# A change to a kernel

A Trainium2 kernel in raw Bass. Each change is traced through the code before it is run; then its result is given, and at the end why.

## The inputs

From the reference program:

~~~python
D_MODEL = 1024
BATCH = 1
SEQ = 512
DEPTH = 2
PLE_DIM = 256
HEAD_DIM = 64
SB_WIDTH = D_MODEL // 4
SB_HEADS = SB_WIDTH // HEAD_DIM
MLA_WIDTH = D_MODEL // 2
MLA_HEADS = MLA_WIDTH // HEAD_DIM
MLA_NOPE_DIM = 64
MLA_ROPE_DIM = 32
MLA_V_DIM = HEAD_DIM
MLA_Q_RANK = 384
MLA_KV_RANK = 256
CONV_WIDTH = D_MODEL // 4
CONV_K = 3
MIX_WIDTH = SB_WIDTH + MLA_WIDTH + CONV_WIDTH
IN_SIZES = (SB_WIDTH, SB_WIDTH, SB_WIDTH,
            MLA_Q_RANK, MLA_KV_RANK, MLA_ROPE_DIM,
            CONV_WIDTH, CONV_WIDTH, CONV_WIDTH)
IN_WIDTH = sum(IN_SIZES)
D_FF = 2816
Q_BLOCK = 128
ROPE_BASE = 10000.0
EPS = 1e-6
NEG_INF = -1e30
N_HEADS_A = 12
N_KV_A = 4
IDX_HEADS = 8
IDX_DIM = 64
IDX_ROPE_DIM = 32
TOPK_MAX = 256
DIL_PATTERNS = ((128, 1), (512, 4), (2048, 16))
HEADS_PER_DIL = 4
N_MEM_HEADS = 4
MEM_TOKENS = 256
D_FF_2 = ((8 * D_MODEL // 3 + 255) // 256) * 256
BLK = 128
ROPE_THETA = 10000.0
NEG = -1e30
A_IN = sum(A_SIZES)
B_IN = sum(B_SIZES)
def setup_inputs(seed=0):
    out = dict(first_inputs(seed))
    for name, value in second_inputs(seed + 1).items():
        if name != "x":
            out[name + "_2"] = value
    return out
def setup_inputs(seed=0):
    import zlib
    import numpy as np
    out = dict(_drawn_inputs(seed))
    spreads = {}
    factors = {'g_mla_q': 6.565,
     'g_mla_kv': 4.512,
     'g_ple_pre': 3.488,
     'l0_norm_mix_2': 7.922,
     'l0_norm_mem_2': 8.0,
     'l0_norm_ffn_2': 7.766,
     'l1_norm_mix_2': 8.0,
     'l1_norm_mem_2': 22.373,
     'l1_norm_ffn_2': 21.551}
    for name, (base, spread) in spreads.items():
        noise = np.random.default_rng([zlib.crc32(name.encode()), seed]).standard_normal(out[name].shape)
        drawn = base * np.exp(spread * noise) if base else spread * noise
        out[name] = __import__('jax').numpy.asarray(drawn.astype(out[name].dtype))
    for name, factor in factors.items():
        out[name] = (out[name] * factor).astype(out[name].dtype)
    return out
~~~

## The kernel

This version passes the check below. Parts that the changes do not touch are left out, as marked.

~~~python
from contextlib import ExitStack, contextmanager
from dataclasses import dataclass
import numpy as np
import concourse.bass as bass
from concourse import mybir
P = 128
D, S, DEPTH = 1024, 512, 2
KD = D // P
QB = S // P
PLE = 256
HD = 64
FF = 2816
KF = FF // P
# ... lines 14 to 26 left out
TILES = 8
# ... lines 28 to 31 left out
HALF = S // 2
HALF_K = KD // 2
EARLY_M = 4
EARLY_PIECES = 12
UP_PIECES, DOWN_PIECES = 2 * PLAIN, EARLY_PIECES + 3 * (KD - EARLY_M)
FFN_PIECES = UP_PIECES + DOWN_PIECES
FFNS = 2 * DEPTH + 2
RING = 4
# ... lines 40 to 46 left out
W_FFN0, W_MIX1, W_FFN1, W_FINAL, W_MEM0, W_MEM1, W_FIRST = range(0, 56, 8)
W_INV = 56
NW = W_INV + 3
C_ID, C_TRI, C_ONEN, C_PMLA, C_PFULL, C_PIDX = range(0, 6 * P, P)
# ... lines 51 to 57 left out
LOG_EXP = "natural_log_exp_and_others"
# ... lines 59 to 76 left out
    def full(self, s, k=1):
        self.items[s.name] = self.items.get(s.name, 0) + k
        return self._value(s) + self.credit.get(s.name, 0)
# ... lines 80 to 98 left out
def program(nc, A, trips):
# ... lines 100 to 106 left out
    def sb(name, shape, dt=F32, offset=None):
        n = int(np.prod(shape[1:])) * (2 if dt == BF16 else 4)
        o = region(-(-n // 32) * 32) if offset is None else offset
        return nc.alloc_sbuf_tensor_at(name, list(shape), dt, offset=o)
    KB, LINE = 1024, 128
    X = sb("X", [P, KD, S])
    HHo, HLo = region(16 * KB), region(16 * KB)
    HH = sb("HH", [P, KD, S], F32R, offset=HHo)
    HL = sb("HL", [P, KD, S], F32R, offset=HLo)
    slot_at = [region(8 * KB) for _ in range(RING)]
    RS = sb("RS", [P, S])
    RYo = region(2 * KB)
    RY = sb("RY", [P, S], offset=RYo)
    YSS = sb("YSS", [P, S])
# ... lines 121 to 128 left out
    Y = sb("Y", [P, KD, S], offset=Yo)
# ... lines 130 to 133 left out
    VALL = sb("VALL", [P, DEPTH * NV + NW])
# ... lines 135 to 146 left out
    raw = [sb(f"raw{j}", [P, TILES * P], offset=o) for j, o in enumerate(slot_at)]
    WL = [sb(f"WL{j}", [P, TILES * P], F32R, offset=o) for j, o in enumerate(slot_at)]
    WH = [sb(f"WH{j}", [P, TILES * P], F32R, offset=o + 4 * KB) for j, o in enumerate(slot_at)]
    HID = sb("HID", [P, KF, S], offset=ar)
    HIDL = sb("HIDL", [P, KF, S], F32R, offset=ar)
# ... lines 152 to 170 left out
    VT = sb("VT", [P, 3, QB, 4 * HD], offset=ar + 76 * KB)
# ... lines 172 to 177 left out
    XM = sb("XM", [P, 2, QB, 2 * 4 * QB], offset=ar + 44 * KB + 1856)
# ... lines 179 to 181 left out
    OL = {"dil": sb("OLb", [P, KD // 2, S], F32R, offset=ar + 64 * KB), "mla": HL}
    OL["dsa"] = sb("OLa", [P, KD, S], F32R, offset=ar + 24 * KB)
    OH["mem_dil"], OL["mem_dil"] = OH["dil"], OL["dil"]
    PH = sb("PH", [P, 2, S], F32R, offset=HHo + 12 * KB)
    PL = sb("PL", [P, 2, S], F32R, offset=HLo + 12 * KB)
    PRAW = sb("PRAW", [P, 2, S], offset=HLo + 8 * KB)
# ... lines 188 to 193 stand in the diff
    SBE = [sb("SBE0", [P, 2, S], offset=SQo), sb("SBE1", [P, 2, S], offset=ar + 52 * KB)]
    SBL = sb("SBL", [P, 2, 10 * P], offset=Yo)
    SBW = sb("SBW", [P, 2, 10 * P], offset=HHo + 4 * KB)
    POSI = sb("POSI", [P, S], I32, offset=HLo)
    POSF = sb("POSF", [P, S], offset=HLo + 2 * KB)
    ARG = sb("ARG", [P, 2, S], offset=HLo + 4 * KB)
    newF = sb("newF", [P, 2, S], offset=HHo)
# ... lines 201 to 207 stand in the diff
        return ctx.enter_context(nc.semaphore(name))
    landed = [sem(f"w_landed{j}") for j in range(RING + 4)]
    a_in, c_in, b_in, a2_in, d_in, ac_in = map(sem, ("a_in", "c_in", "b_in", "a2_in", "d_in", "ac_in"))
    sum_ready, part_hi, part_lo, part_used = map(sem, ("sum_ready", "part_hi", "part_lo", "part_used"))
    seeded, left_read, quad_scaled, quad_silu, quad_done = map(sem, ("seeded", "left_read", "quad_scaled", "quad_silu", "quad_done"))
# ... lines 213 to 219 stand in the diff
    vec_in, cf_in, consts_in = sem("vec_in"), sem("cf_in"), sem("consts_in")
    consts_ok = sem("consts_ok")
    dve_step = sem("dve_step")
    act_step = sem("act_step")
    x_ready, x_held = sem("x_ready"), sem("x_held")
    hh_ready, hl_ready = sem("hh_ready"), sem("hl_ready")
    sq_ready, sq_used = sem("sq_ready"), sem("sq_used", 2)
    xs_ready, xsum_ready = sem("xs_ready"), sem("xsum_ready")
    xms_ready = sem("xms_ready")
    rs_ready, ry_ready = sem("rs_ready"), sem("ry_ready")
    ysq_ready, yss_step, out_free = sem("ysq_ready"), sem("yss_step"), sem("out_free", 2)
    ms_ready = sem("ms_ready")
    half_out, half_sq, half_ms, half_ry = map(sem, ("half_out", "half_sq", "half_ms", "half_ry"))
# ... lines 233 to 239 stand in the diff
    sbo_ready = sem("sbo_ready")
    cv_ready = sem("cv_ready")
# ... lines 242 to 247 left out
    s_ready, nm_ready, p_exp, p_norm, pt_ready, pv_done = map(sem, ("s_ready", "nm_ready", "p_exp", "p_norm", "pt_ready", "pv_done"))
    pt_done = sem("pt_done", 2)
    part_done = sem("part_done")
    lg_ready, lr_ready, lr_used = sem("lg_ready"), sem("lr_ready"), sem("lr_used", 4)
# ... lines 252 to 258 stand in the diff
    pos_in, tab_saved = sem("pos_in"), sem("tab_saved")
    tab_arg, tab_ok = sem("tab_arg"), sem("tab_ok")
    out_done = sem("out_done")
    saved = {k: nc.dram_tensor(f"table_{k}", (P, 2, S), F32, kind="Internal").ap() for k in "FI"}
    ident, tri, onen = cf[:, C_ID:C_ID + P], cf[:, C_TRI:C_TRI + P], cf[:, C_ONEN:C_ONEN + P]
    W_AT = DEPTH * NV
    w_col = lambda c: VALL[:, W_AT + c:W_AT + c + 1]
# ... lines 266 to 336 left out
    def heads_out(t, bank, which, group):
        end, size, c, b = out_groups(which)[group]
        if b is None:
            return t[which][:, c], bank
        return t[which][:, c:c + 3, b * P:(b + 1) * P], bank[:, 0:3 * P].rearrange("p (c n) -> p c n", c=3)
    def ended_group(which, pairs_done):
        ends = [g[0] for g in out_groups(which)]
# ... lines 344 to 350 stand in the diff
        return (PA, PB)[(pair + (which == "mla")) % 2]
    def score_bank(which, i):
# ... lines 353 to 386 left out
        if which in ("mem_dsa", "mem_dil"):
# ... lines 388 to 393 left out
    PART_SLOTS = (8, 0, 1, 9, 2, 10, 3)
# ... lines 395 to 426 left out
    def _(sp):
        n = Counts(sp, credit, trips)
        turn = 0
        def load(j, lag, into=landed):
            v = n.room(piece_used)
            sp.wait_ge(piece_used, v + (AHEAD - lag))
            sp.dma_start(raw[j][:], A["w"][bass.ds(v - 1, 1)].rearrange("a p n -> p (a n)")).then_inc(into[j], 16)
        def ring(pieces, lag=RING):
            nonlocal turn
            for _ in range(pieces):
                load(turn % RING, lag)
                turn += 1
        def rounds(pieces):
            with n.loop(pieces // RING):
                ring(RING)
        def border():
            ring(RING)
            load(RING, RING + 1)
            load(RING + 1, RING + 2)
# ... lines 446 to 456 stand in the diff
                load(SPARE, 3)
                used = (2, 3, 5)
            else:
                ring(RING + 2)
# ... lines 461 to 463 left out
            plain = n.now(piece_used) - UP_PIECES
            a, c, b, a2 = (raw[slots[i]][:] for i in (0, 1, 3, 4))
            v = n.room(pair_index)
            sp.wait_ge(piece_used, plain + used[0])
            part(a, v, 0, a_in)
            sp.wait_ge(piece_used, plain + used[1])
            part(c, v, 1, c_in)
            sp.wait_ge(piece_used, plain + used[2])
# ... lines 472 to 474 left out
            with n.loop(PAIRS - 1):
                v = n.room(pair_index)
                sp.wait_ge(part_used, n.full(part_used))
                part(a, v, 0, a_in)
                sp.wait_ge(part_lo, n.full(part_lo, 4))
                n.full(part_lo, PRODUCTS - 4)
                part(DX, v, 2, d_in)
                sp.wait_ge(part_used, n.full(part_used))
                part(c, v, 1, c_in)
                sp.wait_ge(part_used, n.full(part_used, 2))
                part(b, v, 3, b_in)
                sp.wait_ge(part_used, n.full(part_used))
# ... lines 487 to 489 left out
            turn = 0
            for j, products in enumerate((2, 1, 2, 2)):
                sp.wait_ge(part_used, n.full(part_used, products))
                sp.nop(nofuse=True)
                load(j, RING, down_in)
# ... lines 495 to 502 stand in the diff
            rounds(KD)
            ffn()
# ... lines 505 to 508 left out
        ffn(False)
        rounds(IN_DIL + 4 + KD // 2)
        ffn(False)
        for k in range(KD):
            sp.wait_ge(yb_ready, DEPTH * KD + k + 1)
            sp.dma_start(A["out"][k], Y[:, k]).then_inc(out_done, 16)
        sp.wait_ge(out_done, 16 * KD)
    @block.gpsimd
    def _(pool):
        n = Counts(pool, credit, trips)
        pool.memset(zero[:], 0.0).then_inc(w_hi, 1)
        pool.wait_ge(w_hi, n.full(w_hi))
        turn = 0
        def split(j, tiles):
            w = tiles * P
            pool.wait_ge(landed[j], n.full(landed[j], 16))
            pool.tensor_tensor(WH[j][:, 0:w], raw[j][:, 0:w], zero[:, 0:1].broadcast_to([P, w]), ALU.subtract).then_inc(w_hi, 1)
            pool.wait_ge(w_hi, n.full(w_hi))
            pool.tensor_tensor(WL[j][:, 0:w], raw[j][:, 0:w], WH[j][:, 0:w], ALU.subtract).then_inc(w_split, 1)
        def ring(pieces, tiles=TILES):
            nonlocal turn
            for _ in range(pieces):
                split(turn % RING, tiles)
                turn += 1
# ... lines 533 to 535 left out
        def border():
            ring(RING)
            pool.wait_ge(hl_ready, n.full(hl_ready, 6))
# ... lines 539 to 541 left out
        def add_to(slot, v, j, s):
            pool.dma_start(raw[slot][:], A["ws"][bass.ds((v - 1) * 4 + j, 1)].rearrange("a p n -> p (a n)"), accum_op=ALU.add).then_inc(s, 16)
        def sums(slots, first):
# ... lines 545 to 547 left out
            pool.tensor_tensor(raw[slots[1]][:], raw[slots[1]][:], DX, ALU.add).then_inc(sum_ready, 1)
            pool.wait_ge(sum_ready, n.full(sum_ready))
            if not first:
                pool.wait_ge(part_used, n.full(part_used, 3))
            pool.wait_ge(a_in, n.full(a_in, 16))
            pool.tensor_tensor(raw[slots[2]][:], raw[slots[1]][:], raw[slots[0]][:], ALU.add).then_inc(sum_ready, 1)
            pool.wait_ge(sum_ready, n.full(sum_ready))
            if not first:
                pool.wait_ge(part_used, n.full(part_used, 3))
                n.full(part_used)
            pool.wait_ge(b_in, n.full(b_in, 16))
            pool.tensor_tensor(raw[slots[5]][:], raw[slots[2]][:], raw[slots[3]][:], ALU.add).then_inc(sum_ready, 1)
            n.full(sum_ready)
# ... lines 561 to 571 stand in the diff
                split(SPARE + 1, TILES)
                split(RING - 1, TILES)
                split(SPARE, TILES)
                pool.wait_ge(piece_used, n.full(piece_used, 4))
                n.full(piece_used, FFN_PIECES - 4)
            else:
                n.full(hl_ready, KD)
                ring(RING + 2)
                split(SPARE, TILES)
                split(SPARE + 1, TILES)
                pool.wait_ge(piece_used, n.full(piece_used, 6))
                n.full(piece_used, FFN_PIECES - 6)
            sums(slots, True)
            with n.loop(PAIRS - 1):
# ... lines 586 to 593 stand in the diff
            rounds(KD)
            n.full(piece_used, IN_A + MH + KD)
            ffn()
            n.full(piece_used, 2 + KD)
            ring(RING)
            split(RING, TILES)
            split(RING + 1, TILES)
            n.full(hl_ready, KD)
            ring(RING)
        border()
        rounds(12)
        pool.wait_ge(ch_ready, n.now(ch_ready) + DEPTH * (KQ + KKV) + KD)
        for half in (slice(0, 4), slice(4, 8)):
            pool.tensor_tensor(NL[:, half], NRAW[:, half], NH[:, half], ALU.subtract).then_inc(cl_ready, 4)
# ... lines 608 to 620 left out
    def _(pe):
        n = Counts(pe, credit, trips)
        pe.sem_inc(piece_used, AHEAD)
        taken = 0
        def next_slot():
            nonlocal taken
            taken += 1
            return (taken - 1) % RING
        def piece(slot, out, hi, lo, tiles, start=True, stop=True, cols=(0, P), first_tile=0, done=piece_used):
            for t in range(tiles):
# ... lines 631 to 633 left out
                mm = pe.matmul(out, WH[slot][:, w], lo[:, t], start=False, stop=stop and t == tiles - 1)
            if done is not None:
                mm.then_inc(done, 1)
        def chunk_high(slot, out, k, skip=False):
            w = slice(k * P, (k + 1) * P)
            pe.matmul(out, WH[slot][:, w], HH[:, k], start=k == 0, stop=False, skip_group_check=skip)
            pe.matmul(out, WL[slot][:, w], HH[:, k], start=False, stop=False, skip_group_check=skip)
        def chunk_low(slot, out, k, skip=False):
            mm = pe.matmul(out, WH[slot][:, k * P:(k + 1) * P], HL[:, k], start=False, stop=k == KD - 1, skip_group_check=skip)
            if k == KD - 1:
                mm.then_inc(piece_used, 1)
# ... lines 645 to 648 left out
        def first_four(outs, fill=0):
# ... lines 650 to 672 left out
        def first_four_by_halves(outs):
# ... lines 674 to 706 left out
            for k in range(2, KD):
                pe.wait_ge(hh_ready, n.full(hh_ready))
# ... lines 709 to 712 left out
                pe.wait_ge(hl_ready, n.full(hl_ready))
# ... lines 714 to 717 left out
        def first_two_by_chunk(outs):
            two = [(next_slot(), out) for out in outs]
            pe.wait_ge(w_split, n.full(w_split, 2))
            for k in range(KD):
                pe.wait_ge(hh_ready, n.full(hh_ready))
                for slot, out in two:
                    chunk_high(slot, out, k)
                pe.wait_ge(hl_ready, n.full(hl_ready))
                for slot, out in two:
                    chunk_low(slot, out, k)
        def whole(out, slot=None):
            slot = next_slot() if slot is None else slot
            pe.wait_ge(w_split, n.full(w_split))
            piece(slot, out, HH, HL, KD)
        def whole_around_mean_square(out, slot):
            pe.wait_ge(w_split, n.full(w_split))
# ... lines 734 to 753 stand in the diff
                pe.wait_ge(part_lo, n.full(part_lo, 2 if i == 3 else 1))
            slot = slots[i]
            for half in range(2):
                o = out[:, tokens_of(half)]
                for k in range(HALF_K):
                    w = slice((half * HALF_K + k) * P, (half * HALF_K + k + 1) * P)
                    pe.matmul(o, WH[slot][:, w], hi[:, k], start=start and half == 0 and k == 0, stop=False, skip_group_check=True)
                    pe.matmul(o, WL[slot][:, w], hi[:, k], start=False, stop=False, skip_group_check=True)
                    mm = pe.matmul(o, WH[slot][:, w], lo[:, k], start=False, stop=half == 1 and k == HALF_K - 1, skip_group_check=True)
            mm.then_inc(part_used, 1)
        def pair(p, slots, first=False):
            def sums_split():
                if first:
# ... lines 767 to 784 left out
        def ffn(normed=True, first=False, after_heads=False, by_halves=False):
            nonlocal taken
            slots = PART_SLOTS
            assert taken % RING == 0
            if normed:
                outs = (gate_bank(0), up_bank(0), gate_bank(1), up_bank(1))
                if first:
                    first_by_piece(outs)
                elif after_heads:
                    first_four_by_halves(outs)
                else:
                    first_four(outs, BORDER_FILL)
# ... lines 797 to 801 left out
                if first:
                    keep_clock(MS_Y, S)
                elif after_heads:
# ... lines 805 to 811 stand in the diff
                    whole(up_bank(m))
                pe.wait_ge(gu_free, n.room(gu_free))
# ... lines 814 to 817 left out
            pair(0, slots, first=True)
            pe.wait_ge(gu_free, n.room(gu_free))
            pair(1, slots)
            with n.loop((PAIRS - 3) // 2):
                for p in range(2):
                    pe.wait_ge(quad_done, n.full(quad_done, 4))
                    pair(p, slots)
# ... lines 825 to 829 left out
            for ks in EARLY_K:
                pe.wait_ge(down_lo, n.full(down_lo))
                slot = next_slot()
                for j, k in enumerate(ks):
                    pe.wait_ge(hid_ready, hid + k + 1)
                    for m in range(EARLY_M):
# ... lines 836 to 838 left out
                        mm = pe.matmul(down_bank(m), WH[slot][:, w], HIDL[:, k], start=False, stop=k == KF - 1)
                mm.then_inc(piece_used, 1)
            pe.wait_ge(quad_done, n.full(quad_done, 4))
            for m in range(KD):
# ... lines 843 to 847 left out
                for q, tiles in enumerate(DOWN):
                    pe.wait_ge(down_lo, n.full(down_lo))
                    if by_halves and m == KD - 1:
                        slot, hi, lo = next_slot(), HIDH[:, 8 * q:], HIDL[:, 8 * q:]
                        mm = half_piece(slot, 0, hi, lo, range(tiles), q == 0, q == 2)
                        if q == 2:
                            mm.then_inc(half_out, 1)
                        mm = half_piece(slot, 1, hi, lo, range(tiles), q == 0, q == 2, q == 2)
# ... lines 856 to 860 left out
        def half_piece(slot, half, hi, lo, order, start=True, stop=True, mean_square=False, late={}):
            out, tokens = LAST[half], tokens_of(half)
            for i, t in enumerate(order):
# ... lines 864 to 870 left out
                mm = pe.matmul(out, WH[slot][:, w], lo[:, t, tokens], start=False, stop=stop and i == len(order) - 1)
# ... lines 872 to 972 left out
        def stick_breaking_and_latent_heads():
# ... lines 974 to 986 left out
            def r(i):
                c, b, x = SB_UNITS[i]
                pe.wait_ge(zsp_ready, n.full(zsp_ready))
                for k in range(b, QB):
                    o = sb_bank(i)[:, (k - b) * P:]
                    at = slice(sb_at(k), sb_at(k) + sb_w(k))
                    mm = pe.matmul(o, tri if k == b else onen, SBL[:, x, at], start=False, stop=k == QB - 1, skip_group_check=True)
                mm.then_inc(e_ready, 1)
            def pv(c):
                pe.wait_ge(w_ready, w_base + 2 * QB * (c + 1))
                pe.wait_ge(vt_done, n.now(vt_done))
                for b in range(QB):
                    for x in range(2):
                        h = 2 * c + x
                        mm = pe.matmul(PD[64 * x:64 * x + 64, c, b * P:S], VT[:, 0, b, h * HD:(h + 1) * HD],
# ... lines 1002 to 1052 left out
        def turn(which):
# ... lines 1054 to 1056 left out
        def rotate(ropes, first=0):
# ... lines 1058 to 1060 left out
        def dil_scores():
# ... lines 1062 to 1065 left out
            for j, (c, b) in enumerate(DIL_PAIRS):
# ... lines 1067 to 1077 left out
                for x in range(2):
                    pe.matmul(dil_bank(j, x)[:, dil_first(b):2 * P], identb[:], mb[:, M_BAND + dil_first(b):M_CAUSAL + P],
                              start=False, stop=True, skip_group_check=True)
                    mm = pe.matmul(dil_bank(j, x)[:, 2 * P:S], identb[:], mb[:, M_CAUSAL:M_DIL16 + P],
# ... lines 1082 to 1085 left out
        def dil_exchange():
            pe.wait_ge(xm_ready, n.full(xm_ready))
            for layout, at in ((0, E_TO_STEP), (1, E_TO_BLOCK)):
                mm = pe.matmul(MS_X[:, layout * P:(layout + 1) * P], exch[:, at:at + P], XM[:, layout].rearrange("p r n -> p (r n)"),
                               start=layout == 0, stop=layout == 1, skip_group_check=True)
            mm.then_inc(x_got, 1)
        def dil_weigh():
            base, out_base = n.now(pt_done), n.now(ol_ready)
            turns, weighed = 0, 0
            for j in range(len(DIL_PAIRS) + 2):
# ... lines 1096 to 1104 left out
                if j >= 2:
# ... lines 1106 to 1111 left out
                    for i in sorted(range(len(blocks)), key=lambda i: (blocks[i][1], blocks[i][0])):
# ... lines 1113 to 1115 left out
                        mm = pe.matmul(PD[64 * x:64 * x + 64, c, cols], v, PRT["dil"][:, at:at + P], start=b == 0 and k == 1,
# ... lines 1117 to 1120 left out
        def attend(which, last_sums=None):
# ... lines 1122 to 1127 left out
            def scores(j):
# ... lines 1129 to 1139 left out
                for s in range(last + 1):
                    for x, (h, q, segs, values, cols) in enumerate(pairs[j]):
                        qa, key, mask, at_mask, at_key, w = (q, *segs[s]) if q is not None else segs[s]
                        mm = pe.matmul(score_bank(which, 2 * j + x)[:, at_key:at_key + w], qa, key, start=s == 0,
                                       stop=s == last and mask is None, skip_group_check=True)
                for x, (h, q, segs, values, cols) in enumerate(pairs[j]):
                    for seg in segs:
                        mask, at_mask = seg[-4], seg[-3]
                        if mask is not None:
                            mm = pe.matmul(score_bank(which, 2 * j + x)[:, at_mask:at_mask + mask.shape[-1]], identb[:], mask,
# ... lines 1150 to 1163 left out
            def weigh(j):
# ... lines 1165 to 1174 left out
                for b in range(blocks):
                    for x, (h, q, segs, values, cols) in enumerate(pairs[j]):
                        o = PD[64 * x:64 * x + 64, group % 2, cols]
                        mm = pe.matmul(o, values[b], turned(which, j, x * blocks + b), start=b == 0, stop=b == blocks - 1,
# ... lines 1179 to 1197 left out
        def heads_piece(which, slot, out, first_tile=0, done=piece_used):
            order, late = OUT_ORDER[which]
            for i, t in enumerate(order):
# ... lines 1201 to 1205 left out
                mm = pe.matmul(out, WH[slot][:, w], OL[which][:, t], start=False, stop=t == order[-1])
            mm.then_inc(done, 1)
        def out_projection(which, normed=True):
# ... lines 1209 to 1239 left out
        def project_dsa():
# ... lines 1241 to 1288 left out
                if p - INDEX < 8:
                    rotate_chunk(p - INDEX)
# ... lines 1291 to 1297 stand in the diff
            ropes = rope_list("dil")
            for p in range(4, IN_DIL):
# ... lines 1300 to 1305 left out
        def memory_heads():
            pe.wait_ge(ch_ready, n.full(ch_ready, KD))
            pe.wait_ge(cl_ready, n.full(cl_ready, KD))
            for c in range(4):
                pe.wait_ge(pj_done, n.room(pj_done))
                pe.wait_ge(w_split, n.full(w_split))
                piece(next_slot(), PA[:, c % 2, 0:MEM], NH, NL, KD)
        for layer in range(DEPTH):
# ... lines 1314 to 1326 left out
        for kind in ("dsa", "dil"):
# ... lines 1328 to 1341 left out
            else:
                pe.wait_ge(pt_done, n.now(pt_done))
                for m in range(KD):
                    output_room(False)
                    if m % 2 == 0:
                        pe.wait_ge(w_split, n.full(w_split))
# ... lines 1348 to 1354 stand in the diff
        def load(dst, src, s):
            act.dma_start(dst, src).then_inc(s, 16)
# ... lines 1357 to 1363 stand in the diff
        def tables_for(what):
            act.nop(nofuse=True)
            if what == LOG_EXP:
                act.preload_act_table_set(what)
            else:
                act.preload_act_table(what)
        def rstd(src, out, size, ready, extra=0.0, w=S):
            act.activation(out[:, 0:w], src[:, 0:w], ACT.Ln, scale=-1.0 / size, bias=epsc[:, 0:1]).then_inc(act_step, 1)
            act.wait_ge(act_step, n.full(act_step))
            act.activation(out[:, 0:w], out[:, 0:w], ACT.Exp, scale=-0.5, bias=0.0 if not extra else lnsc[:, 0:1]).then_inc(ready, 1)
        def embed(m):
            done = piece_used if m % 4 == 3 else part_done
            act.wait_ge(done, n.full(done))
            act.activation(PROJ[:, m], em_bank(m), ACT.Copy).then_inc(em_done, 1)
        def full(k, gain):
            act.activation(BF[:, k], X[:, k], ACT.Copy, scale=gain(k)).then_inc(bf_ready, 1)
        def pre_norm(gain, embedding=False, plain=False, before_ffn=False, down_high=None):
            for k in range(KD):
                if down_high is not None and k in DOWN_AHEAD:
                    down_high(DOWN_AHEAD[k])
                act.wait_ge(x_ready, n.full(x_ready))
                if gain is not None:
# ... lines 1386 to 1398 stand in the diff
            for k in range(KD):
                if k % 2 == 0:
                    act.wait_ge(x_in[k // 2], 16)
                if k >= 4:
                    act.wait_ge(hl_ready, k - 3)
                act.activation(x_bank(k), X[:, k], ACT.Copy).then_inc(x_held, 1)
                act.activation(HH[:, k], X[:, k], ACT.Copy, scale=gain(k)).then_inc(hh_ready, 1)
            for k in range(KD):
                act.activation(Y[:, k], X[:, k], ACT.Square).then_inc(xs_ready, 1)
            for k in range(KD):
                full(k, gain)
            act.wait_ge(xms_ready, n.full(xms_ready))
            rstd(MS_X, RS, D, rs_ready)
        def residual_by_halves(gain, pieces, before_ffn=False):
            first, second = tokens_of(0), tokens_of(1)
            def high_half(k, tokens, s):
                act.activation(HH[:, k, tokens], X[:, k, tokens], ACT.Copy, scale=gain(k)).then_inc(s, 1)
            def square(k):
                act.activation(Y[:, k], X[:, k], ACT.Square).then_inc(xs_ready, 1)
# ... lines 1418 to 1421 left out
            act.activation(SQ[:, 1, second], LAST[1], ACT.Square).then_inc(ysq_ready, 1)
# ... lines 1423 to 1444 left out
        def residual(gain, embedding=False, before_ffn=False):
# ... lines 1446 to 1458 left out
        def ffn(normed=True, layer=None):
            tables_for(ACT.Silu)
            slots = PART_SLOTS
# ... lines 1462 to 1671 left out
        def attend(which):
# ... lines 1673 to 1685 left out
            def copy_turned(j):
                nonlocal turns
                slots = turned_slots(which)
                if j >= slots:
                    act.wait_ge(pv_done, used_base + j - slots + 1)
                if which == "mla" and j == 1:
                    act.wait_ge(ol_ready, low_base + 4)
                for g, m in groups(pair_blocks(pairs[j])):
                    at = j % slots * 2 * S + g * P
                    act.wait_ge(pt_ready, n.full(pt_ready))
                    act.activation(PRT[which][:, at:at + m * P], PC[:, turns % 2, 0:m * P], ACT.Copy).then_inc(pt_done, 1)
                    turns += 1
            for j in range(len(pairs) + late + weighed_late):
# ... lines 1699 to 1707 left out
                group = ended_group(which, finished)
                if group is not None:
                    act.wait_ge(pv_done, used_base + finished)
# ... lines 1711 to 1716 stand in the diff
        for at_layer[0] in range(DEPTH):
            ffn()
            residual_by_halves(lambda k: v_col(V_PRE_MIX + k), 3)
            n.full(piece_used, IN_A)
            act.wait_ge(pj_done, n.full(pj_done, 6))
            squares([PROJ[:, C_CQ + c] for c in range(KQ)], MS_Y, QR, RY, extra=1.0)
            squares([PROJ[:, C_CQ + KQ + c] for c in range(KKV)], MS_X, KVR, YSS)
            for c in range(KQ + KKV):
                act.activation(CH[:, c], PROJ[:, C_CQ + c], ACT.Copy, scale=v_col(V_MQ + c)).then_inc(ch_ready, 1)
# ... lines 1726 to 1736 left out
            for m in range(KD + 1):
# ... lines 1738 to 1741 left out
                if m > 0:
                    act.wait_ge(yb_ready, n.full(yb_ready))
# ... lines 1744 to 1750 left out
        for kind in ("dsa", "dil"):
# ... lines 1752 to 1759 left out
            def memory_high(k):
                gain = w_col((W_MEM0 if kind == "dsa" else W_MEM1) + k)
# ... lines 1762 to 1793 left out
    def _(dve):
# ... lines 1795 to 1827 left out
        def residual_by_halves(post, gain, scratch):
# ... lines 1829 to 1860 left out
            for k in range(2, KD):
# ... lines 1862 to 1869 left out
                dve.tensor_tensor(X[:, k], X[:, k], scratch, ALU.add).then_inc(x_ready, 1)
# ... lines 1871 to 1873 left out
            low_part(KD - 1, gain)
            add_pair_of_squares(6, 2)
            dve.wait_ge(dve_step, n.now(dve_step))
            dve.tensor_tensor(Y[:, 0], Y[:, 0], Y[:, 1], ALU.add).then_inc(xsum_ready, 1)
        def add_pair_of_squares(at, more):
            dve.wait_ge(xs_ready, n.full(xs_ready, more))
            dve.wait_ge(dve_step, n.now(dve_step))
            dve.tensor_tensor(Y[:, 0:2], Y[:, 0:2], Y[:, at:at + 2], ALU.add).then_inc(dve_step, 1)
            n.full(dve_step)
        def sum_squares():
            dve.wait_ge(xs_ready, n.full(xs_ready, KD))
            step(dve.tensor_tensor(Y[:, 0:4], Y[:, 0:4], Y[:, 4:8], ALU.add))
            step(dve.tensor_tensor(Y[:, 0:2], Y[:, 0:2], Y[:, 2:4], ALU.add))
# ... lines 1887 to 1899 stand in the diff
                    ins.then_inc(xsum_ready, 1)
            def low_and_square(k):
                if gain is not None:
                    low_part(k, gain)
                sum_square(k)
            for m in range(KD):
                if down_low is not None and m in DOWN_AHEAD:
                    down_low(DOWN_AHEAD[m])
                if early_bank is not None and m < EARLY_M:
# ... lines 1909 to 1915 left out
                dve.tensor_tensor(X[:, m], X[:, m], bank, ALU.add).then_inc(x_ready, 1)
# ... lines 1917 to 1920 left out
        def add_squares(m):
            dve.wait_ge(ysq_ready, n.full(ysq_ready, 2 if m == 1 else 1))
            dve.tensor_tensor(YSS[:], SQ[:, 0] if m == 1 else YSS[:], SQ[:, m % 2], ALU.add).then_inc(yss_step, 1)
            dve.wait_ge(yss_step, n.full(yss_step))
        def ffn(normed=True, embedding=False):
            dve.wait_ge(rs_ready, n.full(rs_ready))
            slots = PART_SLOTS
# ... lines 1928 to 1958 left out
            def scale(bank, half, sign):
                by = RS[:, tokens_of(half)].unsqueeze(1).broadcast_to([P, 2, HALF])
# ... lines 1961 to 2129 left out
        def low_of(src, c, which="mla"):
# ... lines 2131 to 2151 left out
        def turn(ropes, bank=None, first=0):
# ... lines 2153 to 2164 left out
        def attend(which, steps=None):
# ... lines 2166 to 2318 left out
        def selection_steps(count):
            nonlocal selected
            for _ in range(min(count, len(SELECTION) - selected)):
                selection_step(*SELECTION[selected])
                selected += 1
        def angle(inv, tab, t):
            x, y = ARG[:, 0], ARG[:, 1]
            quarter, shift = ((0.25, np.pi / 2), (0.0, 0.0))[t]
            step(dve.tensor_scalar(x, POSF[:], w_col(W_INV + inv), None, ALU.mult))
            step(dve.tensor_scalar(y, x, 1.0 / TWO_PI, quarter, ALU.mult, ALU.add))
            step(dve.tensor_scalar(y, y, ROUND, None, ALU.add))
            step(dve.tensor_scalar(y, y, ROUND, None, ALU.subtract))
            for part in (PI_A, PI_B, PI_C):
                step(dve.scalar_tensor_tensor(out=x, in0=y, scalar=-part, in1=x, op0=ALU.mult, op1=ALU.add))
# ... lines 2333 to 2339 stand in the diff
            dve.wait_ge(hh_ready, n.full(hh_ready))
            dve.scalar_tensor_tensor(out=HL[:, k], in0=x_bank(k), scalar=w_col(W_FIRST + k), in1=HH[:, k],
                                     op0=ALU.mult, op1=ALU.subtract).then_inc(hl_ready, 1)
            n.full(hl_ready)
# ... lines 2344 to 2351 left out
        for layer in range(DEPTH):
# ... lines 2353 to 2389 left out
        for kind in ("dsa", "dil"):
# ... lines 2391 to 2430 left out
            else:
# ... lines 2432 to 2441 left out
                for p in range(8, IN_DIL):
                    take(kind, p)
                    g, c = p // 6, p % 6
                    if g < 3 and c >= 4:
                        turn(ropes[4 * g + 2 * (c - 4):4 * g + 2 * (c - 4) + 2])
# ... lines 2447 to 2453 left out
                dil_rest()
            plain_residual((1, 1) if kind == "dsa" else (0, 1), lambda k: w_col((W_FFN0 if kind == "dsa" else W_FFN1) + k))
# ... lines 2456 to 2464 stand in the diff
    cf[k, C_ID + k] = 1
    cf[:, C_TRI:C_TRI + P] = -(k[:, None] >= k[None, :]).astype(np.float32)
    cf[:, C_ONEN:C_ONEN + P] = -1
    inv = np.zeros((P, 3), np.float32)
    for col, (c, starts, half) in enumerate(((C_PMLA, (0, 32, 64, 96), ROPE // 2), (C_PFULL, (0, 64), HD // 2), (C_PIDX, (0, 64), 16))):
# ... lines 2470 to 2489 left out
def weight_stream(a):
# ... lines 2491 to 2500 left out
    def ffn(gate, up, down):
        nonlocal ffns
        for m in range(PLAIN):
            put(tiles(gate, m))
            put(tiles(up, m))
        for p in range(PAIRS):
            m = PLAIN + p
            for j, (block, k) in enumerate(((m, 0), (m + PAIRS, 0), (m + PAIRS, HALF_K), (m, HALF_K))):
                for half, w in enumerate((gate, up)):
                    pairs[ffns, p, j, :, half * HALF_K:(half + 1) * HALF_K] = tiles(w, block)[:, k:k + HALF_K]
        ffns += 1
        early = [tiles(down, m) for m in range(EARLY_M)]
        for ks in [(0,)] + [(k, k + 1) for k in range(1, KF - 1, 2)] + [(KF - 1,)]:
            put(*[t[:, k:k + 1] for k in ks for t in early])
        for m in range(EARLY_M, KD):
            t = tiles(down, m)
            for q in range(3):
                put(t[:, 8 * q:8 * q + DOWN[q]])
# ... lines 2519 to 2596 left out
def build(nc, arrays, trips):
    A = {k: nc.dram_tensor(f"in_{k}", v.shape, mybir.dt.from_np(v.dtype), kind="ExternalInput").ap() for k, v in arrays.items()}
    A["out"] = nc.dram_tensor("out_0", (KD, P, S), F32, kind="ExternalOutput").ap()
# ... lines 2600 to 2605 left out
    for _ in range(2):
# ... lines 2607 to 2611 left out
~~~

## The check

Each version is built for the chip and then run in the instruction-level simulator with its race detector on. The run must end, and the outputs must be finite and agree with the reference within bounds. A version can fail by a data race, a semaphore race, a deadlock, NaN or inf, wrong values, a read of memory that it has not written, or a refusal by the build. The simulator fills memory that was never written with NaN and refuses most reads of bytes that still belong to an earlier tile.

## Change 1, to the kernel above

~~~diff
--- before.py
+++ after.py
@@ -188,6 +188,7 @@
     NRAW = sb("NRAW", [P, KD, MEM], offset=Yo)
     PR = sb("PR", [P, 8 * S], offset=Yo)
     PR2 = sb("PR2", [P, 8 * S], offset=HLo)
+    SCALED = sb("SCALED", [P, KD, S], offset=HLo)
     PRM = sb("PRM", [P, 8 * MEM], offset=SQo)
     PRT = {"mla": sb("PRTa", [P, 4 * S], offset=SQo)}
     PRT["dsa"] = PRT["dil"] = PRT["mem_dil"] = sb("PRTb", [P, 8 * S], offset=HHo)
@@ -201,7 +202,7 @@
     newI = sb("newI", [P, 2, S], offset=HHo + 4 * KB)
     PA, PB, PC, PD = (ctx.enter_context(nc.psum_tensor(f"ps{x}", [P, 2, S], F32)) for x in "ABCD")
     MS_Y, MS_X = PD[:, 0], PD[:, 1]
-    x_square = lambda k: Y[:, 0] if k == 0 else (PA[:, 1], MS_Y)[k % 2]
+    x_square = lambda k: Y[:, 0] if k == 0 else YSS[:] if k == KD - 1 else (PA[:, 1], MS_Y)[k % 2]
     credit = {}
     def sem(name, start=0):
         credit[name] = start
@@ -213,7 +214,7 @@
     down_in = [sem(f"down_in{j}") for j in range(RING)]
     down_hi, down_lo = sem("down_hi"), sem("down_lo")
     bf_ready, tf_ready, th_ready, tl_ready = map(sem, ("bf_ready", "tf_ready", "th_ready", "tl_ready"))
-    w_hi = sem("w_hi")
+    w_hi, warm, first_hi, first_lo = map(sem, ("w_hi", "warm", "first_hi", "first_lo"))
     w_split = sem("w_split")
     piece_used = sem("piece_used", AHEAD)
     x_in = [sem(f"x_in{k}") for k in range(4)]
@@ -233,7 +234,7 @@
     half_x, half_hh, half_hl = map(sem, ("half_x", "half_hh", "half_hl"))
     gs_ready, sg_ready, hidh_ready, hid_ready = map(sem, ("gs_ready", "sg_ready", "hidh_ready", "hid_ready"))
     gu_free = sem("gu_free")
-    yb_ready = sem("yb_ready")
+    yb_ready, final_scaled = sem("yb_ready"), sem("final_scaled")
     pj_done = sem("pj_done", 2)
     vt_ready, vt_done = sem("vt_ready"), sem("vt_done", 2)
     z_ready, zl_ready, zsp_ready, e_ready, w_ready = map(sem, ("z_ready", "zl_ready", "zsp_ready", "e_ready", "w_ready"))
@@ -252,7 +253,7 @@
     sel_ready, mask_ready = sem("sel_ready"), sem("mask_ready")
     xm_ready, x_got, x_taken, xd_ready, xe_ready = map(sem, ("xm_ready", "x_got", "x_taken", "xd_ready", "xe_ready"))
     dil_norm = sem("dil_norm")
-    qs_taken = sem("qs_taken")
+    qs_taken, last_square = sem("qs_taken"), sem("last_square")
     p_in, p_ready = sem("p_in"), sem("p_ready")
     em_done = sem("em_done")
     mem_in, late_in = sem("mem_in"), sem("late_in")
@@ -344,7 +345,8 @@
         return ends.index(pairs_done) if pairs_done in ends else None
     def ahead_of(which):
         return 2, 3, 1 if which == "mla" else 2
-    BORDER_FILL = 3 * S
+    BORDER_FILL, WARM = 3 * S, 4
+    OUT_STEPS = ((0, 2), (2, 2), (4, 2), (6, 1), (7, 1))
     START_FILL = {"dsa": 2 * S}
     EXCHANGE_FILL = 2 * S
     def score_banks(which, pair):
@@ -446,11 +448,17 @@
             ring(RING, RING + 2)
         def part(to, v, j, s):
             sp.dma_start(to, A["ws"][bass.ds((v - 1) * 4 + j, 1)].rearrange("a p n -> p (a n)")).then_inc(s, 16)
-        def ffn(normed=True):
+        def ffn(normed=True, first=False):
             nonlocal turn
             slots = PART_SLOTS
             if normed:
-                ring(RING)
+                if first:
+                    ring(1)
+                    for k in (2, 6):
+                        sp.dma_start(X[:, k:k + 2], A["x"][:, k:k + 2]).then_inc(x_in[k // 2], 16)
+                    ring(RING - 1)
+                else:
+                    ring(RING)
                 load(SPARE, RING + 1)
                 load(SPARE + 1, RING + 2)
                 load(RING - 1, 3)
@@ -495,8 +503,8 @@
             with n.loop(DOWN_PIECES // RING - 1):
                 for j in range(RING):
                     load(j, RING, down_in)
-        for _ in range(DEPTH):
-            ffn()
+        for layer in range(DEPTH):
+            ffn(first=layer == 0)
             border()
             rounds(8)
             rounds(MH)
@@ -561,11 +569,14 @@
             pool.wait_ge(a2_in, n.full(a2_in, 16))
             add_to(slots[4], v, 1, ac_in)
             n.full(ac_in, 16)
-        def ffn(normed=True):
+        def ffn(normed=True, first=False):
             nonlocal turn
             slots = PART_SLOTS
             if normed:
-                ring(RING)
+                if first:
+                    n.full(landed[0], 16)
+                    turn = 1
+                ring(RING - 1 if first else RING)
                 pool.wait_ge(hl_ready, n.full(hl_ready, 6))
                 n.full(hl_ready, 2)
                 split(SPARE, TILES)
@@ -586,8 +597,8 @@
                 sums(slots, False)
             n.full(part_used, PRODUCTS)
             turn = 0
-        for _ in range(DEPTH):
-            ffn()
+        for layer in range(DEPTH):
+            ffn(first=layer == 0)
             border()
             rounds(12)
             rounds(MH, KQ + KKV)
@@ -734,20 +745,38 @@
             piece(slot, out, HH, HL, KD // 2, stop=False, done=None)
             mean_square_x()
             piece(slot, out, HH[:, KD // 2:], HL[:, KD // 2:], KD // 2, start=False, first_tile=KD // 2)
-        def mean_square_x():
+        def mean_square_x(plain=False):
             pe.wait_ge(cf_in, 16)
             pe.wait_ge(xsum_ready, n.full(xsum_ready))
-            pe.matmul(MS_X, onen, Y[:, 0], start=True, stop=True).then_inc(xms_ready, 1)
+            mm = pe.matmul(MS_X, onen, Y[:, 0], start=True, stop=not plain)
+            if plain:
+                pe.wait_ge(last_square, n.full(last_square))
+                mm = pe.matmul(MS_X, onen, YSS[:], start=False, stop=True)
+            mm.then_inc(xms_ready, 1)
         def first_by_piece(outs):
-            for i, out in enumerate(outs):
-                slot = next_slot()
+            slots = [next_slot() for _ in outs]
+            def second(k):
+                if k == 0:
+                    pe.wait_ge(w_split, n.full(w_split))
+                chunk_high(slots[1], outs[1], k)
+                chunk_low(slots[1], outs[1], k)
+            pe.wait_ge(warm, 1)
+            for _ in range(WARM):
+                pe.matmul(PB[:, 1], YSS[:, 0:P], YSS[:], start=True, stop=True)
+            pe.wait_ge(first_lo, 1)
+            for k in range(KD):
+                pe.wait_ge(hh_ready, n.full(hh_ready))
+                chunk_high(slots[0], outs[0], k)
+                if k >= 3:
+                    second(k - 3)
+                pe.wait_ge(hl_ready, n.full(hl_ready))
+                chunk_low(slots[0], outs[0], k)
+            for k in range(KD - 3, KD):
+                second(k)
+            for slot, out in zip(slots[2:], outs[2:]):
                 pe.wait_ge(w_split, n.full(w_split))
                 for k in range(KD):
-                    if i == 0:
-                        pe.wait_ge(hh_ready, n.full(hh_ready))
                     chunk_high(slot, out, k)
-                    if i == 0:
-                        pe.wait_ge(hl_ready, n.full(hl_ready))
                     chunk_low(slot, out, k)
         def product(i, slots, out, start, hi, lo):
             if i != 6:
@@ -805,7 +834,7 @@
                     pe.matmul(MS_Y, identb[:], mb[:], start=True, stop=True)
             else:
                 first_two_by_chunk((gate_bank(0), up_bank(0)))
-                mean_square_x()
+                mean_square_x(plain=True)
                 pe.matmul(MS_Y, identb[:], mb[:], start=True, stop=True)
                 for m in (1, 2):
                     whole(gate_bank(m))
@@ -1291,7 +1320,7 @@
             pe.wait_ge(lr_used, used + len(LOGITS))
         def project_dil():
             first_two_by_chunk((PB[:, 0], PB[:, 1]))
-            mean_square_x()
+            mean_square_x(plain=True)
             whole(PA[:, 0])
             whole(PA[:, 1])
             n.room(pj_done, 4)
@@ -1348,7 +1377,7 @@
                         held = next_slot()
                     heads_piece("dil", held, PC[:, m % 2], 4 * (m % 2), piece_used if m % 2 else part_done)
             ffn(False)
-        mean_square_x()
+        mean_square_x(plain=True)
     @block.scalar
     def _(act):
         n = Counts(act, credit, trips)
@@ -1357,7 +1386,7 @@
         act.sem_inc(out_free, 2)
         act.sem_inc(vt_done, 2)
         load(VALL[:], A["vec"], vec_in)
-        for k in range(0, KD, 2):
+        for k in (0, 4):
             load(X[:, k:k + 2], A["x"][:, k:k + 2], x_in[k // 2])
         load(cf[:], A["cf"], cf_in)
         load(MRAW[:], A["mask"], consts_in)
@@ -1386,13 +1415,14 @@
                     act.activation(HH[:, k], X[:, k], ACT.Copy, scale=gain(k)).then_inc(hh_ready, 1)
                 if plain and 3 <= k:
                     act.wait_ge(qs_taken, n.full(qs_taken))
-                act.activation(x_square(k) if plain else Y[:, k], X[:, k], ACT.Square).then_inc(xs_ready, 1)
+                act.activation(x_square(k) if plain else Y[:, k], X[:, k], ACT.Square).then_inc(
+                    last_square if plain and k == KD - 1 else xs_ready, 1)
+                if plain and gain is None:
+                    act.activation(SCALED[:, k], X[:, k], ACT.Copy, scale=w_col(W_FINAL + k)).then_inc(final_scaled, 1)
                 if before_ffn:
                     full(k, gain)
                 if embedding and k + 2 < KD:
                     embed(k + 2)
-            if plain:
-                n.full(qs_taken)
             act.wait_ge(xms_ready, n.full(xms_ready))
             rstd(MS_X, RS, D, rs_ready)
         def input_norm(gain):
@@ -1711,6 +1741,9 @@
                     out, bank = heads_out(OH, PD[:, group % 2], which, group)
                     act.activation(out, bank, ACT.Copy).then_inc(oh_ready, 1)
             n.full(pv_done, len(pairs))
+        tables_for(LOG_EXP)
+        act.wait_ge(landed[0], n.full(landed[0], 16))
+        act.activation(WH[0][:], raw[0][:], ACT.Copy).then_inc(first_hi, 1)
         act.wait_ge(vec_in, 16)
         act.wait_ge(consts_ok, 1)
         input_norm(lambda k: w_col(W_FIRST + k))
@@ -1887,13 +1920,15 @@
             dve.tensor_tensor(Y[:, 0], Y[:, 0], Y[:, 1], ALU.add).then_inc(xsum_ready, 1)
         def plain_residual(per, gain, early_bank=None, down_low=None):
             def sum_square(k):
+                if k == KD - 1:
+                    return
                 dve.wait_ge(xs_ready, n.full(xs_ready))
                 if k == 0:
                     return
                 if k > 1:
                     dve.wait_ge(qs_taken, n.now(qs_taken))
                 ins = dve.tensor_tensor(Y[:, 0], Y[:, 0], x_square(k), ALU.add)
-                if k < KD - 1:
+                if k < KD - 2:
                     ins.then_inc(qs_taken, 1)
                     n.full(qs_taken)
                 else:
@@ -2333,7 +2368,10 @@
             step(dve.tensor_scalar(x, x, float(shift), 3.14159250, ALU.add, ALU.min))
             dve.tensor_scalar(tab[:, t], x, -3.14159250, None, ALU.max).then_inc(tab_arg, 1)
             dve.wait_ge(tab_arg, n.full(tab_arg))
+        dve.memset(YSS[:], 0.0).then_inc(warm, 1)
         dve.memset(epsc[:], EPS).then_inc(consts_ok, 1)
+        dve.wait_ge(first_hi, 1)
+        dve.tensor_tensor(WL[0][:], raw[0][:], WH[0][:], ALU.subtract).then_inc(first_lo, 1)
         dve.wait_ge(vec_in, 16)
         for k in range(KD):
             dve.wait_ge(x_held, n.full(x_held))
@@ -2456,9 +2494,10 @@
             down_low = ffn(False)
             plain_residual((3, 3), (lambda k: w_col(W_MIX1 + k)) if kind == "dsa" else None, down_bank, down_low)
         dve.wait_ge(rs_ready, n.full(rs_ready))
-        for k in range(KD):
-            dve.scalar_tensor_tensor(out=Y[:, k], in0=X[:, k], scalar=w_col(W_FINAL + k), in1=RS[:],
-                                     op0=ALU.mult, op1=ALU.mult).then_inc(yb_ready, 1)
+        dve.wait_ge(final_scaled, n.full(final_scaled, KD))
+        for k, w in OUT_STEPS:
+            by = RS[:].unsqueeze(1).broadcast_to([P, w, S])
+            dve.tensor_tensor(Y[:, k:k + w], SCALED[:, k:k + w], by, ALU.mult).then_inc(yb_ready, w)
 def constants():
     cf = np.zeros((P, NC_F), np.float32)
     k = np.arange(P)
~~~

### Trace

1. The diff in order.
 - `SCALED` [P,8,512] F32 at `HLo`.
 - `x_square(7)` becomes `YSS`.
 - New semaphores: `warm`, `first_hi`, `first_lo`, `final_scaled`, `last_square`.
 - Constants `WARM = 4` and `OUT_STEPS`.
 - SP `ffn(first)` issues X chunks 2-3 and 6-7 after one piece.
 - Pool `ffn(first)` skips slot 0.
 - PE: `mean_square_x(plain)` gains a second matmul, `first_by_piece` is rewritten, and three callers pass `plain=True`.
 - Act: fewer X loads, last square on `last_square`, `SCALED` copies, `n.full(qs_taken)` removed, slot 0 high part made.
 - DVE: `sum_square` skips k=7, `YSS` memset, `WL[0]`, final output in five steps.

2. Slot 0 at start. Act waits `landed[0]` at 16 and copies `raw[0]` to `WH[0]` (F32R, offset o+4 KB). DVE waits `first_hi`, then writes `WL[0]` over `raw[0]` at offset o. `raw` is 1024×4 B = 4 KB, so `WH` and `raw` do not overlap. The in-place subtract has the shape pool's `split` has. PE waits `first_lo`, which implies `first_hi`. SP's next load into slot 0 waits for `piece_used`, which slot 0's last `chunk_low` raises after both. The bytes are ordered.

3. Does pool lose count? `n.full(landed[0], 16)` advances pool's count to 16 with no wait, and `turn = 1` with `ring(3)` splits slots 1, 2, 3, leaving `turn` at 4. The next wait on `landed[0]` asks for 32. `w_split` loses one increment. PE formerly waited four times in `first_by_piece`; now it waits once in `second(0)` and twice for `slots[2:]`, three in all. The counts agree.

4. Could the start deadlock? SP's first load needs the `AHEAD` credit that PE gives with `pe.sem_inc` first. Act reaches the `landed[0]` wait after DMA starts and other instructions that do not wait. DVE raises `warm` and `consts_ok` before it waits `first_hi`. Act raises `first_hi` before waiting `consts_ok`. PE waits `warm`, then `first_lo`. No back edge appears.

5. X loads. Act fills chunks 0-1 and 4-5 onto `x_in[0]`, `x_in[2]`; SP fills 2-3 and 6-7 onto `x_in[1]`, `x_in[3]`. Act waits 16 on each at k=0,2,4,6. Every chunk is written once, and each semaphore gets 16 from one DMA, which the Trainium skill's DMA page gives as the count at which all data has landed.

6. `first_by_piece` loop. k=0: hh 1, slot 0 high, hl 1, slot 0 low. k=3: hh 4, high, then `second(0)` reads HH[0] and HL[0], ready since trip 0. k=7: `second(4)`, then `chunk_low(7)` of slot 0 raises `piece_used`; then `second(5..7)`, with slot 1's raise at 7. The release order stays 0, 1, 2, 3. Act's wait `hl_ready, k - 3` depends on DVE alone, so PE delays cannot close a cycle. Groups of slots 0 and 1 interleave in different banks, so neither `first_mm` clears the other's bits.

7. Warm matmuls read `YSS` after the memset and write `PB[:, 1]`. Could another engine use that bank then? `input_norm` writes `x_bank(k)` in PSUM at that time. Its definition and the gate banks' are left out. The wait `k - 3` for k≥4 shows reuse of four banks; whether `PB[:, 1]` is among `outs` is not printed. `project_dil` pairs `PB[:, 0]` and `PB[:, 1]` as accumulators, which says nothing of the first ffn. No printed line shows a conflict. Within PE, issue order protects a later group's start.

8. `qs_taken` in plain residuals. DVE increments at k=1..5 (`k < KD - 2`), five times; k=6 takes the else branch and raises `xsum_ready`. Act waits at k=3..7, five times. Formerly six increments met five waits and one `n.full`; that line is removed, so the totals match again. At k=3 Act needs the sum of k=1 done, which frees `MS_Y`; at k=4 the sum of k=2, which frees `PA[:, 1]`; at k=6 the sum of k=4. `xs_ready` gets 7 raises and 7 waits.

9. Last square. Act writes `YSS` at k=7 and raises `last_square`; PE waits it before the second matmul. The first matmul has start=True, stop=False, the second start=False, so MS_X accumulates onto it. Plain residuals: two per kind, four. PE's plain calls: two `ffn(False)`, one in `project_dil`, one at the end, four. The pairing is one to one. PE's read of `YSS` precedes `xms_ready`, which Act waits before any next plain pass.

10. Is `YSS` live elsewhere when Act writes it? Printed uses are layer sums in `add_squares` and the `squares(..., YSS)` call, both in the layer loop before the memory kinds. Buffers that might lie over `RYo` are in left-out lines, and nothing printed places one there during a plain residual. `PA[:, 1]` and `MS_Y` get later PE writes after `mean_square_x`, whose `xsum_ready` follows every DVE read of them.

11. `SCALED` over HL. It is written only with `gain is None`, which DVE's matching call gives only for the last residual. HL's last PE reads are the gate and up pieces of the last `ffn(False)`, issued before the down matmuls. Each Act copy follows `x_ready`, which follows a DVE read of a down bank, which follows PE completion. The skill's TensorE page says matmuls start and complete in program order, so those HL reads are over. With gain None there is no `low_part` writing HL. Size 8×512×4 = 16 KB equals HL's region.

12. Final output. DVE waits `rs_ready`, then `final_scaled` at 8, matching eight copies. Steps cover 0-1, 2-3, 4-5, 6, 7 and raise 2+2+2+1+1 = 8. SP's wait for chunk k is `DEPTH*KD + k + 1`; chunk 0 passes only after the first step, chunk 7 only at 8. Y[:, 0] was read by PE before `xms_ready`, hence before `rs_ready`. `RS` broadcast and operands are SBUF, [P,w,512] each; X·w·RS is the same product up to rounding.

13. Act's table: `tables_for(LOG_EXP)` runs before the Copy, and Ln and Exp follow in `rstd`. The skill puts copy in every set as filler, so the Copy is safe.

14. Weighing. The counts close: `w_split` 3 with 3, `qs_taken` 5 with 5, `last_square` 4 with 4. The riskiest access is `SCALED` over HL, closed by the down matmul to `x_ready` chain. The residue is the bank of the warm matmuls and unseen overlays of `YSS`. The forecast is a pass.

Verdict before the run: it passes the check (chance of passing: 81 in 100).

### Result

The version passed the check. It also gave the right result on a Trainium2 chip.

## Why change 1 passed

A near version failed with a semaphore race:

~~~text
SemaphoreRace: Pool (I-1610) increments semaphore 137:w_split from 1 to 2 and is not ordered after PE (I-2723)'s wait for it >= 1, which can be met by DVE (I-23205) (incremented it to 1) and also by this update: on hardware the wait may pass after either.
~~~

From that version to this one:

~~~diff
--- before.py
+++ after.py
@@ -577,5 +577,5 @@
                     n.full(landed[0], 16)
                     turn = 1
-                ring(RING - turn)
+                ring(RING - 1 if first else RING)
                 pool.wait_ge(hl_ready, n.full(hl_ready, 6))
                 n.full(hl_ready, 2)
@@ -765,5 +765,4 @@
                 pe.matmul(PB[:, 1], YSS[:, 0:P], YSS[:], start=True, stop=True)
             pe.wait_ge(first_lo, 1)
-            pe.wait_ge(w_split, n.full(w_split))
             for k in range(KD):
                 pe.wait_ge(hh_ready, n.full(hh_ready))
@@ -2374,5 +2373,4 @@
         dve.wait_ge(first_hi, 1)
         dve.tensor_tensor(WL[0][:], raw[0][:], WH[0][:], ALU.subtract).then_inc(first_lo, 1)
-        dve.sem_inc(w_split, 1)
         dve.wait_ge(vec_in, 16)
         for k in range(KD):
~~~

The version holds most narrowly where slot 0's split moves from Pool to Act and DVE. DVE announces it on a semaphore of its own, `.then_inc(first_lo, 1)`, and PE waits `pe.wait_ge(first_lo, 1)` before slot 0's chunks. `w_split` then has Pool alone as its source in this ffn: `ring(RING - 1 if first else RING)` gives slots 1, 2 and 3, met by one wait in `second(0)` and two for `slots[2:]`.

The near version also had `dve.sem_inc(w_split, 1)` and a `pe.wait_ge(w_split, n.full(w_split))` before the chunk loop. Its totals in this ffn matched too: one DVE and three Pool increments against four waits. The message names the fault: PE's wait for at least 1 can be met by DVE's increment or by Pool's (I-1610), which no line orders after that wait or after DVE's increment. Slot 0's bytes were not the fault: the near version has the `first_lo` wait too, as the unchanged lines of the diff show. The rule, one wait with unordered increments that can each meet it, comes from the message. Removing those two lines removes the second source. The near version's `ring(RING - turn)` is not named by the message; its effect alone is not run.

The other count also closes: five `qs_taken` increments against five waits in each plain residual.

The trace in hindsight. Step 3 decided it, though only by counting: three `w_split` increments against three waits. It did not ask which engines raise `w_split`, and the near version's counts there, four and four, agree as well. Step 2 orders slot 0's bytes with `first_hi` and `first_lo`, but the near version has both semaphores as well; what sets this version apart in this ffn is that DVE raises no `w_split`.

Step 10 is false in "Buffers that might lie over `RYo`": `RYo` is the offset of `RY`, and `YSS` takes a region of its own. Its list of the printed uses of `YSS` also omits the memset and the warm matmuls that step 7 names, which run at the start, and the callers of `add_squares` are left out.

Step 6's "different banks", step 7's bank of the warm matmuls and step 11's claim about the last reads of HL rest on left-out lines. The pass shows no race reported there in the simulator, and the chip run gave the right result; step 14's overlay doubt is answered to the same extent.

To carry over. When one piece of a counted stream is handed to another engine, check that each increment that a wait on the stream's semaphore does not count is ordered after that wait or after the increments that it counts; matching totals do not show it.
